# A change to a kernel

A Trainium2 kernel in Tile for eight cores. Each change is traced through the code before it is run; then its result is given, and at the end why.

## The inputs

From the reference program:

~~~python
D_MODEL = 1024
BATCH = 1
SEQ = 1024
DEPTH = 1
MEM_LEN = 256
HG_HEADS = 4
HG_DK = 128
HG_DV = 128
HG_WIDTH = HG_HEADS * HG_DV
HG_CHUNK = 64
SG_GROUPS = 4
SG_DIM = 128
SG_WIDTH = SG_GROUPS * SG_DIM
SG_CHUNK = 128
MIX_WIDTH = HG_WIDTH + SG_WIDTH
IN_WIDTH = 4 * HG_WIDTH + 2 * SG_WIDTH
X_HEADS = 4
X_HEAD_DIM = D_MODEL // X_HEADS
D_FF = 2816
ALPHA = (2.0 * DEPTH) ** 0.25
BETA = (8.0 * DEPTH) ** -0.25
LN_EPS = 1e-5
kernel_name = "hybrid_hgrn2_sgu_macaron_deepnorm"
_drawn_inputs = setup_float32
def setup_float32(seed: int = 0) -> dict:
    key = jax.random.key(0)
    ks = iter(jax.random.split(key, 48))
    L = DEPTH
    def nrm(shape, scale):
        return jax.random.normal(next(ks), shape, jnp.float32) * scale
    def gain(shape):
        return 1.0 + nrm(shape, 0.05)
    def bias(shape):
        return nrm(shape, 0.01)
    d_in = D_MODEL ** -0.5
    f_in = D_FF ** -0.5
    return {
        "x": nrm((BATCH, SEQ, D_MODEL), 1.0),
        "mem": nrm((BATCH, MEM_LEN, D_MODEL), 1.0),
        "ffn1_w_gate": nrm((L, D_MODEL, D_FF), d_in),
        "ffn1_w_up": nrm((L, D_MODEL, D_FF), d_in),
        "ffn1_w_down": nrm((L, D_FF, D_MODEL), f_in * BETA),
        "ln1_g": gain((L, D_MODEL)),
        "ln1_b": bias((L, D_MODEL)),
        "w_in": nrm((L, D_MODEL, IN_WIDTH), d_in),
        "hg_lb_logits": nrm((DEPTH + 1, HG_HEADS, HG_DK), 0.5),
        "hg_norm_g": gain((L, HG_DV)),
        "sg_ln_g": gain((L, SG_GROUPS, SG_DIM)),
        "sg_ln_b": bias((L, SG_GROUPS, SG_DIM)),
        "sg_w_s": nrm((L, SG_GROUPS, SG_CHUNK, SG_CHUNK), SG_CHUNK ** -0.5),
        "sg_b_s": gain((L, SG_GROUPS, SG_CHUNK)),
        "w_out": nrm((L, MIX_WIDTH, D_MODEL), (MIX_WIDTH ** -0.5) * BETA),
        "ln2_g": gain((L, D_MODEL)),
        "ln2_b": bias((L, D_MODEL)),
        "mem_ln_g": gain((L, D_MODEL)),
        "mem_ln_b": bias((L, D_MODEL)),
        "xa_w_q": nrm((L, D_MODEL, D_MODEL), d_in),
        "xa_w_k": nrm((L, D_MODEL, D_MODEL), d_in),
        "xa_w_v": nrm((L, D_MODEL, D_MODEL), d_in * BETA),
        "xa_w_o": nrm((L, D_MODEL, D_MODEL), d_in * BETA),
        "ln3_g": gain((L, D_MODEL)),
        "ln3_b": bias((L, D_MODEL)),
        "ffn2_w_gate": nrm((L, D_MODEL, D_FF), d_in),
        "ffn2_w_up": nrm((L, D_MODEL, D_FF), d_in),
        "ffn2_w_down": nrm((L, D_FF, D_MODEL), f_in * BETA),
        "ln4_g": gain((L, D_MODEL)),
        "ln4_b": bias((L, D_MODEL)),
    }
def setup_float32(seed=0):
    import zlib
    import numpy as np
    out = dict(_drawn_inputs(seed))
    spreads = {}
    factors = {'ln1_b': 4.805,
     'hg_norm_g': 5.016,
     'sg_ln_g': 7.085,
     'sg_ln_b': 30.206,
     'sg_b_s': 5.238,
     'ln2_b': 5.637,
     'mem_ln_g': 8.0,
     'mem_ln_b': 41.0,
     'ln3_b': 5.657,
     'ln4_b': 5.86}
    for name, (base, spread) in spreads.items():
        noise = np.random.default_rng([zlib.crc32(name.encode()), seed]).standard_normal(out[name].shape)
        drawn = base * np.exp(spread * noise) if base else spread * noise
        out[name] = __import__('jax').numpy.asarray(drawn.astype(out[name].dtype))
    for name, factor in factors.items():
        out[name] = (out[name] * factor).astype(out[name].dtype)
    return out
def setup_inputs():
    return {k: jnp.asarray(v).astype(jnp.bfloat16) for k, v in setup_float32(0).items()}
~~~

## The kernel

This version passes the check below. Parts that the changes do not touch are left out, as marked.

~~~python
import numpy as np
from concourse import bass, mybir
from concourse.libnrt import PhysicalAddress, get_dma_mask_from_physical, logical_to_physical_core_id
F32 = mybir.dt.float32
BF16 = mybir.dt.bfloat16
U16 = mybir.dt.uint16
AF = mybir.ActivationFunctionType
OP = mybir.AluOpType
AX = mybir.AxisListType
P = 128
KB = 8
KORD = (4, 5, 6, 0, 7, 1, 2, 3)
D = 1024
ALPHA = 2.0 ** 0.25
EPS = 1e-5
EPS_R = EPS / (ALPHA * ALPHA)
BIG = 1e34
def input_shard_spec():
    tok2 = ("core_a", "core_b")
    all8 = ("core_a", "core_b", "hbm")
    return {
        "x": (None, tok2, None),
# ... lines 23 to 31 left out
def kernel(tc, ins, outs):
    nc = tc.nc
    V, A, T, G, S = nc.vector, nc.scalar, nc.tensor, nc.gpsimd, nc.sync
    out = outs[0]
    before = np.zeros((8 * P, 8), np.float32)
# ... lines 37 to 40 left out
    with ExitStack() as st:
        cst = st.enter_context(tc.tile_pool(name="cst", bufs=1))
        wp = st.enter_context(tc.tile_pool(name="wp", bufs=10))
        act = st.enter_context(tc.tile_pool(name="act", bufs=1))
        rot = st.enter_context(tc.tile_pool(name="rot", bufs=2))
        pmm = st.enter_context(tc.tile_pool(name="pmm", bufs=4, space=bass.MemoryType.PSUM))
        py = st.enter_context(tc.tile_pool(name="py", bufs=1, space=bass.MemoryType.PSUM))
        ptr = st.enter_context(tc.tile_pool(name="ptr", bufs=2, space=bass.MemoryType.PSUM))
        def mm_bank(shape, dt=F32):
            return pmm.tile(shape, dt, tag="mm", name="mm")
        def tr_bank(shape):
            return ptr.tile(shape, BF16, tag="tr", name="tr")
        def ybank():
            return [py.tile([P, 512], F32, tag=f"y{h}", name=f"y{h}") for h in range(2)]
        COLS = ((0, 512), (512, 896), (896, 1024))
        def ypieces(y, z):
            return [y[0][:], y[1][:, 0:384], z[:, 0:P]]
        fz = cst.tile([P, 512], BF16, name="fz")
        V.memset(fz[:], 0.0)
        def fill(n):
            ps = mm_bank([P, 512])
            for i in range(n):
                m = T.matmul(ps[:], lhsT=fz[:, 0:P], rhs=fz[:], start=True, stop=True)
                if i == 0:
                    tc.keep_in_program_order(m)
        part_mine = act.tile([P, D], BF16, name="part_mine")
        part_recv = act.tile([P, D], BF16, name="part_recv")
        kv_mine = act.tile([P, 512], BF16, name="kv_mine")
        kv_all = act.tile([P, 8, 512], BF16, name="kv_all")
        be_mine = act.tile([P, 4], F32, name="be_mine")
        be_all = act.tile([P, 8, 4], F32, name="be_all")
        st_mine = act.tile([P, 512], BF16, name="st_mine")
        st_all = act.tile([P, 8, 512], BF16, name="st_all")
        o_mine = act.tile([P, D], BF16, name="o_mine")
        o_all = act.tile([P, 7, D], BF16, name="o_all")
        cc = st.enter_context(tc.collective(
            replica_groups=[list(range(8))],
            shared_outs=[part_recv[:], kv_all[:], be_all[:], st_all[:], o_all[:]], sems=14))
        s_part, s_kv, s_be, s_st, s_h3, s_part2, *s_o = cc.sems
        region = [None]
        def order(*engines):
            if region[0] is not None:
                region[0].__exit__(None, None, None)
            region[0] = tc.manual_schedule(engines=set(engines)) if engines else None
            if engines:
                region[0].__enter__()
        PE, ACT, DVE, POOL = (mybir.EngineType.PE, mybir.EngineType.Activation, mybir.EngineType.DVE,
                              mybir.EngineType.Pool)
        order(PE)
        xin = [act.tile([P, D], BF16, tag="tmp", bufs=8, name="xin") for _ in range(2)]
# ... lines 91 to 94 left out
        issued, depth = [], 3
        def load(out, in_):
            d = S.dma_start(out=out, in_=in_)
            if len(issued) >= depth:
                tc.add_manual_dep(d.ins, issued[-depth].ins.name, mybir.DependencyInfo(
                    mybir.DependencyClass.Sync, mybir.DependencyReason.DATA), reason="pace")
            issued.append(d)
        def wtile():
            return wp.tile([P, 4096], BF16, tag="w", name="w")
        wg, wu, wd = ins["ffn1_w_gate"], ins["ffn1_w_up"], ins["ffn1_w_down"]
        f1_gu = []
        for p in range(6):
# ... lines 107 to 109 left out
            for j, w in enumerate((wg, wu)):
                for k0, k1 in (((0, 4), (4, 8)) if p == 0 else ((0, 8),)):
                    load(out=tv[:, j, k0:k1, 0:n],
                         in_=w[0, k0 * P:k1 * P, p * 256:p * 256 + n].rearrange("(k p) n -> p k n", p=P))
            f1_gu.append(tv)
            if p == 2:
                memt = act.tile([P, 2, D], BF16, tag="m6", name="memt")
                load(out=memt[:], in_=ins["mem"][0].rearrange("(b p) d -> p b d", p=P))
        def load_rows(w, r0, nb):
            t = wtile()
            tv = t[:].rearrange("p (b n) -> p b n", b=4)
            for b0 in range(0, nb, 2):
                b1 = min(b0 + 2, nb)
                load(out=tv[:, b0:b1, :],
                     in_=w[r0 + b0 * P:r0 + b1 * P, :].rearrange("(b p) n -> p b n", p=P))
            return tv
        def load_cols(w, c0, n):
            t = wtile()
            tv = t[:].rearrange("p (k n) -> p k n", k=KB)
            for k0 in (0, 4):
                load(out=tv[:, k0:k0 + 4, 0:n],
                     in_=w[k0 * P:(k0 + 4) * P, c0:c0 + n].rearrange("(k p) n -> p k n", p=P))
            return tv
# ... lines 133 to 137 left out
        sgw = act.tile([P, 4, P], BF16, name="sgw")
# ... lines 139 to 143 left out
        w_v = load_cols(w_in, 2560, 512)
        w_u = load_cols(w_in, 2048, 512)
        w_g = load_cols(w_in, 1536, 512)
        w_o = [load_rows(ins["w_out"][0], b * 512, 4) for b in range(2)]
        depth = 2
        w_xq = [load_cols(ins["xa_w_q"][0], b * 512, 512) for b in range(2)]
        depth = 3
        w_xo = [load_rows(ins["xa_w_o"][0], b * 512, 4) for b in range(2)]
        f2 = []
# ... lines 153 to 157 left out
        ident = cst.tile([P, P], BF16, name="ident")
        G.memset(ident[:], 0.0)
        G.affine_select(out=ident[:], in_=ident[:], compare_op=OP.not_equal, fill=1.0, base=0,
                        pattern=[[-1, P]], channel_multiplier=1)
        tri = cst.tile([P, P], BF16, name="tri")
        G.memset(tri[:], 1.0)
        G.affine_select(out=tri[:], in_=tri[:], compare_op=OP.is_ge, fill=0.0, base=0,
                        pattern=[[1, P]], channel_multiplier=-1)
        ones = cst.tile([P, P], BF16, name="ones")
        G.memset(ones[:], 1.0)
        epsr = cst.tile([P, 2], F32, name="epsr")
        G.memset(epsr[:], EPS_R)
        mhalf = cst.tile([P, 4], F32, name="mhalf")
        G.memset(mhalf[:], -0.5)
        segm = cst.tile([P, 4, P], F32, name="segm")
        G.memset(segm[:], 1.0)
        G.memset(segm[:, :, 0:1], 0.0)
        rows = cst.tile([P, P], BF16, name="rows")
        G.memset(rows[:], 0.0)
# ... lines 177 to 193 left out
        bsb = act.tile([P, 4, P], BF16, name="bsb")
        G.dma_start(out=bsb[:].rearrange("p g c -> p (g c)"),
                    in_=ins["sg_b_s"][0].rearrange("g c -> (g c)").unsqueeze(0).to_broadcast([P, 512]))
        ln4r = cst.tile([1, 2, D], BF16, name="ln4r")
        G.dma_start(out=ln4r[:, 0, :], in_=ins["ln4_g"][0:1, :])
        G.dma_start(out=ln4r[:, 1, :], in_=ins["ln4_b"][0:1, :])
        ln4 = cst.tile([P, 2, D], BF16, name="ln4")
        pid_g = G.partition_id()
        bef = cst.tile([P, 8], F32, name="bef")
        G.dma_start(out=bef[:], in_=before_t[bass.ds(pid_g * P, P), :])
        xT = act.tile([P, KB, 256], BF16, tag="x4", name="xT")
# ... lines 205 to 207 left out
        for b in range(2):
            for hf in range(2):
# ... lines 210 to 214 left out
                else:
                    A.copy(out=xT[:, 4:8, bass.ds(off_a[1 - b] * P, P)], in_=tp[:])
            fill(2)
        def ln_stats(y, eps):
            stt = rot.tile([P, 3, 6], F32, tag="bst", name="bst")
            for i, t in enumerate(y):
                V.bn_stats(out=stt[:, i, :], in_=t)
            mv = rot.tile([P, 2], F32, tag="mv", name="mv")
            V.bn_aggr(out=mv[:], in_=stt[:, 0:len(y), :].rearrange("p a b -> p (a b)"))
            rs = rot.tile([P, 2], F32, tag="rs", name="rs")
            V.tensor_scalar(out=mv[:, 1:2], in0=mv[:, 1:2], scalar1=eps, scalar2=None, op0=OP.add)
            G.tensor_tensor(out=rs[:, 0:1], in0=mv[:, 1:2], in1=mhalf[:, 0:1], op=OP.pow)
            G.tensor_scalar(out=rs[:, 1:2], in0=mv[:, 0:1], scalar1=rs[:, 0:1], scalar2=-1.0,
                            op0=OP.mult, op1=OP.mult)
            return mv, rs
        def ln_norm(y, mv, rs):
            n = rot.tile([P, D], BF16, tag="nrm", bufs=3, name="nrm")
            c = 512
            for t in y[1:]:
                w = t.shape[-1]
                V.tensor_scalar(out=n[:, c:c + w], in0=t, scalar1=mv[:, 0:1], scalar2=rs[:, 0:1],
                                op0=OP.subtract, op1=OP.mult)
                c += w
            A.activation(out=n[:, 0:512], in_=y[0], func=AF.Identity, scale=rs[:, 0:1], bias=rs[:, 1:2])
            return n
        def ln_out(n, gn, bn, dst, c0=0, dve=True):
            for hf in (1, 0):
                tp = tr_bank([P, 4, P])
                for k in range(4):
                    kk = hf * 4 + k
                    T.transpose(tp[:, k, :], n[:, kk * P:(kk + 1) * P], ident[:])
                for k in range(4):
                    kk = hf * 4 + k
                    if hf == 0 or not dve:
                        A.activation(out=dst[:, kk, c0:c0 + P], in_=tp[:, k, :], func=AF.Identity,
                                     scale=pc(gn, kk), bias=pc(bn, kk))
                    else:
                        V.tensor_scalar(out=dst[:, kk, c0:c0 + P], in0=tp[:, k, :], scalar1=pc(gn, kk),
                                        scalar2=pc(bn, kk), op0=OP.mult, op1=OP.add)
        def ln_T(y, eps, gn, bn, dst, which):
            n = ln_norm(y, *ln_stats(y, eps))
            fill(5)
            bc = []
            for hf in range(2):
                ps = mm_bank([P, 512])
                m = T.matmul(ps[:], lhsT=ones[0:1, :], rhs=ln4r[:, which, hf * 512:hf * 512 + 512], start=True, stop=True)
                tc.keep_in_program_order(m)
                bc.append(ps)
            fill(2)
            ln_out(n, gn, bn, dst)
            for hf in range(2):
                A.copy(out=ln4[:, which, hf * 512:hf * 512 + 512], in_=bc[hf][:])
        hT = act.tile([P, 11, 256], BF16, tag="h7", name="hT")
        h1T = act.tile([P, KB, P], BF16, tag="hres", bufs=2, name="h1T")
        mT = act.tile([P, KB, 256], BF16, name="mT")
        mem_n = []
        for p in range(6):
            if p == 3:
                order(PE, ACT, DVE)
                prm = cst.tile([P, P], F32, name="prm")
                tp = tr_bank([P, 4, P])
                T.transpose(tp[:, 0, :], rows[:], ident[:])
                V.tensor_copy(out=prm[:], in_=tp[:, 0, :])
                def pc(nm, i):
                    return prm[:, col[nm] + i:col[nm] + i + 1]
            if p in (3, 4):
                my = [memt[:, p - 3, 0:512], memt[:, p - 3, 512:1024]]
                mem_n.append(ln_norm(my, *ln_stats(my, EPS)))
            if p > 3:
                ln_out(mem_n[p - 4], "mem_ln_g", "mem_ln_b", mT, (p - 4) * P)
            nb = 2 if p < 5 else 1
            gp = mm_bank([P, 2, 256])
            up = mm_bank([P, 2, 256])
            for dst, j in ((gp, 0), (up, 1)):
                for b in range(nb):
# ... lines 290 to 292 left out
            sg = rot.tile([P, 2, 256], F32, tag="sg", name="sg")
# ... lines 294 to 296 left out
        kt = act.tile([P, 4, 4, P], BF16, tag="m6", name="kt")
        sc = act.tile([P, 4, P], BF16, name="sc")
        G.memset(kt[:], 0.0)
        G.memset(sc[:], 0.0)
        lb = cst.tile([P, 3, 4], F32, name="lb")
        lo = col["hg_lb_logits"]
        V.tensor_tensor(out=lb[:, 1, :], in0=prm[:, lo + 4:lo + 8], in1=prm[:, lo:lo + 4], op=OP.subtract)
        A.activation(out=lb[:, 2, :], in_=lb[:, 1, :], func=AF.Exp)
        V.tensor_scalar(out=lb[:, 2, :], in0=lb[:, 2, :], scalar1=1.0, scalar2=None, op0=OP.add)
        V.reciprocal(out=lb[:, 0, :], in_=lb[:, 2, :])
        V.tensor_scalar(out=lb[:, 1, :], in0=lb[:, 0, :], scalar1=-1.0, scalar2=1.0, op0=OP.mult, op1=OP.add)
        V.tensor_scalar(out=lb[:, 2, :], in0=lb[:, 1, :], scalar1=-1.0, scalar2=None, op0=OP.mult)
        sgl = act.tile([P, 4], F32, name="sgl")
        V.tensor_scalar(out=sgl[:], in0=prm[:, col["sg_ln_g"]:col["sg_ln_g"] + 4], scalar1=1.0 / ALPHA, scalar2=None,
                        op0=OP.mult)
        def ffn1_down(dst, hf, c0, first, last):
            for b in range(11):
                T.matmul(dst[:], lhsT=hT[:, b, c0:c0 + P], rhs=f1_d[b // 4][:, b % 4, hf * 512:hf * 512 + 512],
                         start=(first and b == 0), stop=(last and b == 10), skip_group_check=True)
        for hf in range(2):
# ... lines 317 to 320 left out
            else:
                V.tensor_copy(out=part_mine[:, 512:1024], in_=yp[:])
        def to_partner(dst, src, sem):
            for arm in tc.SwitchCoreId([POOL], n=128):
                me = arm.pa.phys
                pa = PhysicalAddress.from_phys(me ^ 1)
                cc.remote_dma(dst, src, remote_sem=sem, pid=pa.pnc, routing_id=pa.rid,
                              dma_engine_mask=get_dma_mask_from_physical(me, me ^ 1))
            cc.wait_inc(sem, 16, acquire=[dst])
        to_partner(part_recv[:], part_mine[:], s_part)
        def residual(dst, c0, c1, src, t0):
            for kk in range(c0 // P, c1 // P):
                T.matmul(dst[:, kk * P - c0:(kk + 1) * P - c0], lhsT=src[:, kk, t0:t0 + P], rhs=ident[:],
                         start=(kk == c0 // P), stop=False, skip_group_check=True)
        def own(dst, c0, c1):
            for b in range(11):
                T.matmul(dst, lhsT=hT[:, b, P:2 * P], rhs=f1_d[b // 4][:, b % 4, c0:c1],
                         start=False, stop=False, skip_group_check=True)
        def add_part(dst, c0, c1):
            T.matmul(dst, lhsT=ident[:], rhs=part_recv[:, c0:c1], start=False, stop=True, skip_group_check=True)
# ... lines 341 to 350 left out
        n1 = ln_norm(y, *ln_stats(y, EPS_R))
        kvp = mm_bank([P, 512])
        for k in range(KB):
            T.matmul(kvp[:, 0:256], lhsT=wkvv[:, 0, k, :], rhs=mT[:, k, :], start=(k == 0), stop=(k == KB - 1))
        for mb in range(2):
            for k in range(KB):
                T.matmul(kvp[:, 256 + mb * P:256 + (mb + 1) * P], lhsT=mT[:, k, mb * P:(mb + 1) * P],
                         rhs=wkvv[:, 1, k, :], start=(k == 0), stop=(k == KB - 1))
        wT = act.tile([P, 4, P], BF16, name="wT")
        tp = tr_bank([P, 4, P])
        for g in range(4):
            T.transpose(tp[:, g, :], sgw[:, g, :], ident[:])
        V.tensor_tensor(out=wT[:], in0=tp[:], in1=tri[:].unsqueeze(1).to_broadcast([P, 4, P]), op=OP.mult)
        fill(3)
        ln_out(n1, "ln1_g", "ln1_b", h1T)
        A.copy(out=kv_mine[:], in_=kvp[:])
        inc = cc.remote_dma_broadcast_einops(kv_all[:], kv_mine[:], remote_sem=s_kv, repeat="R p f -> S p R f")
        cc.wait_inc(s_kv, inc, acquire=[kv_all[:]])
        def proj_T_h(ps, w, src, heads):
            for h in heads:
                for k in KORD:
                    T.matmul(ps[:, h, :], lhsT=w[:, k, h * P:(h + 1) * P], rhs=src[:, k, :],
                             start=(k == KORD[0]), stop=(k == KORD[-1]))
        def proj_T(w, src):
            ps = mm_bank([P, 4, P])
            proj_T_h(ps, w, src, range(4))
            return ps
# ... lines 378 to 390 left out
        def out_part(dst, c0, c1, w, src, kks, last):
            for kk in kks:
                T.matmul(dst, lhsT=src[:, kk, :], rhs=w[kk // 4][:, kk % 4, c0:c1],
                         start=False, stop=(last and kk == kks[-1]), skip_group_check=True)
        def proj_tok(w, src):
            ps = mm_bank([P, 512])
            for k in range(KB):
                T.matmul(ps[:], lhsT=src[:, k, :], rhs=w[:, k, :], start=(k == 0), stop=(k == KB - 1))
            return ps
        order(PE, ACT, DVE, POOL)
        sig = act.tile([P, 4, P], F32, tag="tmp", bufs=8, name="sig")
        lf = act.tile([P, 4, P], F32, tag="tmp", bufs=8, name="lf")
        kk_ = act.tile([P, 4, P], F32, name="kk_")
        bcs = act.tile([P, 4, P], F32, name="bcs")
        iv = act.tile([P, 512], BF16, name="iv")
        dke = act.tile([P, 4, P], F32, tag="tmp", bufs=8, name="dke")
        kdT = act.tile([P, 4, P], BF16, name="kdT")
        bm_ = act.tile([P, 4, 4, 32], F32, tag="tmp", bufs=8, name="bm_")
        es = [act.tile([P, 4, P], F32, tag="ke", bufs=4, name="ke") for _ in range(4)]
        eb = act.tile([P, 4, P], F32, tag="tmp", bufs=8, name="eb")
        qh = act.tile([P, 4, P], BF16, name="qh")
        qt = act.tile([P, 4, P], BF16, name="qt")
        kd = act.tile([P, 4, P], BF16, name="kd")
        vg = act.tile([P, 4, P], F32, tag="tmp", bufs=8, name="vg")
        uT = act.tile([P, 4, P], F32, tag="tmp", bufs=8, name="uT")
# ... lines 416 to 420 left out
        sgb = act.tile([P, 4, P], F32, name="sgb")
        for g in range(4):
            V.scalar_tensor_tensor(out=sgb[:, g, :], in0=rp[:, g, :], scalar=pc("sg_ln_b", g), in1=bsb[:, g, :],
                                   op0=OP.mult, op1=OP.add)
        ivp = proj_tok(w_iv, h1T)
        qp = proj_T(w_q, h1T)
        vp = proj_tok(w_v, h1T)
        A.activation(out=sig[:], in_=fp[:], func=AF.Tanh, scale=0.5)
        V.tensor_scalar(out=sig[:], in0=sig[:], scalar1=0.5, scalar2=0.5, op0=OP.mult, op1=OP.add)
        for hh in range(2):
            hs = slice(2 * hh, 2 * hh + 2)
# ... lines 432 to 443 left out
        V.tensor_copy(out=be_mine[:], in_=bcs[:, :, P - 1])
        inc = cc.remote_dma_broadcast_einops(be_all[:], be_mine[:], remote_sem=s_be, repeat="R p f -> S p R f")
        cc.wait_inc(s_be, inc, acquire=[be_all[:]])
        b4 = bcs[:].rearrange("p h (i t) -> p h i t", t=32)
        mid = bcs[:, :, 15:P:32]
        def ke_sub(E, i):
            n = 32 * (i + 1)
            E.tensor_tensor(out=es[i][:, :, 0:n], in0=bcs[:, :, 0:n], in1=mid[:, :, i:i + 1].to_broadcast([P, 4, n]),
                            op=OP.subtract)
        def ke_exp(i):
            n = 32 * (i + 1)
            A.activation(out=es[i][:, :, 0:n], in_=es[i][:, :, 0:n], func=AF.Exp, scale=-1.0)
        def ke_mul(i):
            n = 32 * (i + 1)
            V.scalar_tensor_tensor(out=kt[:, i, :, 0:n], in0=es[i][:, :, 0:n], scalar=BIG, in1=kk_[:, :, 0:n],
                                   op0=OP.min, op1=OP.mult)
        ke_sub(V, 3)
        ke_sub(V, 2)
        G.tensor_tensor(out=bm_[:], in0=b4, in1=mid.unsqueeze(3).to_broadcast([P, 4, 4, 32]), op=OP.subtract)
        ke_sub(G, 1)
        ke_sub(G, 0)
        for hh in range(2):
            hs = slice(2 * hh, 2 * hh + 2)
            for h in (2 * hh, 2 * hh + 1):
                A.activation(out=dke[:, h, :], in_=bcs[:, h, :], func=AF.Exp, scale=-1.0, bias=bcs[:, h, P - 1:P])
            V.tensor_tensor(out=kdT[:, hs, :], in0=dke[:, hs, :], in1=kk_[:, hs, :], op=OP.mult)
        tp = tr_bank([P, 4, P])
        for h in range(4):
            T.transpose(tp[:, h, :], kdT[:, h, :], ident[:])
        A.activation(out=bm_[:], in_=bm_[:], func=AF.Exp)
        A.activation(out=eb[:], in_=bcs[:], func=AF.Exp)
        A.copy(out=iv[:], in_=ivp[:])
        ke_exp(3)
# ... lines 477 to 479 left out
        V.scalar_tensor_tensor(out=qt[:], in0=bm_[:].rearrange("p h i t -> p h (i t)"), scalar=BIG, in1=qp[:],
                               op0=OP.min, op1=OP.mult)
        V.tensor_copy(out=kd[:], in_=tp[:])
        V.tensor_tensor(out=qh[:], in0=eb[:], in1=qp[:], op=OP.mult)
# ... lines 484 to 487 left out
        uu = mm_bank([P, 4, P])
        proj_T_h(uu, w_u, h1T, (0, 1))
        upp = mm_bank([P, 4, P])
        for h in range(4):
            T.matmul(upp[:, h, :], lhsT=kd[:, h, :], rhs=iv[:, h * P:(h + 1) * P], start=True, stop=True)
        A.copy(out=st_mine[:], in_=upp[:].rearrange("p h d -> p (h d)"))
        A.activation(out=vg[:], in_=vp[:].rearrange("p (g c) -> p g c", g=4), func=AF.Gelu_apprx_tanh)
        inc = cc.remote_dma_broadcast_einops(st_all[:], st_mine[:], remote_sem=s_st, repeat="R p f -> S p R f")
        cc.wait_inc(s_st, inc, acquire=[st_all[:]])
        proj_T_h(uu, w_u, h1T, (2, 3))
        A.activation(out=uT[:], in_=uu[:], func=AF.Gelu_apprx_tanh)
        gp = proj_tok(w_g, h1T)
        scp = mm_bank([P, 4, P])
        for h in range(4):
            for i in range(4):
                T.matmul(scp[:, h, 32 * i:32 * i + 32], lhsT=kt[:, i, h, :], rhs=qt[:, h, 32 * i:32 * i + 32],
                         start=True, stop=True)
        bmk = act.tile([P, 8, 4], F32, name="bmk")
        sfx = act.tile([P, 8, 4], F32, name="sfx")
        G.tensor_tensor(out=bmk[:], in0=be_all[:], in1=bef[:].unsqueeze(2).to_broadcast([P, 8, 4]), op=OP.mult)
        G.tensor_copy(out=sfx[:, 6, :], in_=bmk[:, 7, :])
        for c in range(5, -1, -1):
            G.tensor_tensor(out=sfx[:, c, :], in0=sfx[:, c + 1, :], in1=bmk[:, c + 1, :], op=OP.add)
        vst = act.tile([P, 4, 6], F32, name="vst")
        vmv = act.tile([P, 4, 2], F32, name="vmv")
# ... lines 513 to 516 left out
        vrs = act.tile([P, 4], F32, name="vrs")
        V.tensor_scalar(out=vrs[:], in0=vmv[:, :, 1], scalar1=EPS, scalar2=None, op0=OP.add)
        G.tensor_tensor(out=vrs[:], in0=vrs[:], in1=mhalf[:], op=OP.pow)
        V.copy_predicated(out=sc[:], mask=tri[:].bitcast(U16).unsqueeze(1).to_broadcast([P, 4, P]), data=scp[:])
        ub = act.tile([P, 4, P], F32, tag="tmp", bufs=8, name="ub")
        G.tensor_tensor(out=ub[:], in0=uT[:], in1=sgb[:], op=OP.mult)
        ug = act.tile([P, 4, P], F32, tag="tmp", bufs=8, name="ug")
        for g in range(4):
            A.activation(out=ug[:, g, :], in_=uT[:, g, :], func=AF.Copy, scale=sgl[:, g:g + 1])
        vn = act.tile([P, 4, P], BF16, name="vn")
# ... lines 527 to 529 left out
        gt = act.tile([P, 512], F32, tag="tmp", bufs=8, name="gt")
        A.activation(out=gt[:], in_=gp[:], func=AF.Tanh, scale=0.5)
        wgt = act.tile([P, 8, 4], F32, name="wgt")
        A.activation(out=wgt[:, 0:7, :], in_=sfx[:, 0:7, :], func=AF.Exp)
        V.tensor_tensor(out=wgt[:, 0:7, :], in0=wgt[:, 0:7, :], in1=bef[:, 0:7].unsqueeze(2).to_broadcast([P, 7, 4]),
                        op=OP.mult)
        sp = mm_bank([P, 4, P])
        for g in range(4):
            T.matmul(sp[:, g, :], lhsT=vn[:, g, :], rhs=wT[:, g, :], start=True, stop=True)
# ... lines 539 to 542 left out
        mixT = act.tile([P, 8, P], BF16, name="mixT")
        V.tensor_tensor(out=ug[:], in0=sp[:], in1=ug[:], op=OP.mult)
        V.scalar_tensor_tensor(out=mixT[:, 4:8, :], in0=ub[:], scalar=1.0 / ALPHA, in1=ug[:], op0=OP.mult, op1=OP.add)
        us = act.tile([P, 7, 4, P], BF16, tag="h7", name="us")
        gs_ = act.tile([P, 4, P], F32, tag="tmp", bufs=8, name="gs_")
        n_us = 0
        for pr_ in range(2):
            for c in range(7):
                for h in (2 * pr_, 2 * pr_ + 1):
                    src = st_all[:, c, h * P:(h + 1) * P]
                    e = "AVGAVAVGAVAVAVVGAVAVAGVAVAVA"[n_us]
                    n_us += 1
                    if e == "G":
                        G.tensor_scalar(out=us[:, c, h, :], in0=src, scalar1=wgt[:, c, h:h + 1], scalar2=None,
                                        op0=OP.mult)
                    elif e == "A":
                        A.activation(out=us[:, c, h, :], in_=src, func=AF.Copy, scale=wgt[:, c, h:h + 1])
                    else:
                        V.tensor_scalar(out=us[:, c, h, :], in0=src, scalar1=wgt[:, c, h:h + 1], scalar2=None,
                                        op0=OP.mult)
        V.scalar_tensor_tensor(out=gs_[:].rearrange("p h d -> p (h d)"), in0=gt[:], scalar=1.0, in1=gp[:],
                               op0=OP.add, op1=OP.mult)
        sq = act.tile([P, 4, P], F32, tag="tmp", bufs=8, name="sq")
        ss = act.tile([P, 4], F32, name="ss")
        rr = act.tile([P, 4], F32, name="rr")
        og = act.tile([P, 4, P], F32, tag="tmp", bufs=8, name="og")
        oa = act.tile([P, 4, P], BF16, name="oa")
        for pr_ in range(2):
# ... lines 571 to 577 left out
            V.tensor_tensor(out=og[:, hs, :], in0=ops[pr_][:], in1=gs_[:, hs, :], op=OP.mult)
            V.tensor_scalar(out=rr[:, hs], in0=ss[:, hs], scalar1=1.0 / P, scalar2=EPS, op0=OP.mult, op1=OP.add)
            G.tensor_tensor(out=rr[:, hs], in0=rr[:, hs], in1=mhalf[:, hs], op=OP.pow)
        for i in range(2):
            out_part(yb[i][:, 0:COLS[i][1] - COLS[i][0]], *COLS[i], w_o, mixT, (4, 5, 6, 7), False)
        for pr_ in range(2):
            hs = slice(2 * pr_, 2 * pr_ + 2)
            for h in (2 * pr_, 2 * pr_ + 1):
# ... lines 586 to 591 left out
        def out_last(yb, w, src, kks, done):
            z = mm_bank([P, 512])
            y = ypieces(yb, z)
            for i in range(2):
                out_part(y[i], *COLS[i], w, src, kks, True)
            residual(y[2], *COLS[2], done, 0)
            out_part(y[2], *COLS[2], w, src, range(KB), True)
            return y
        y = out_last(yb, w_o, mixT, (0, 1, 2, 3), h1T)
        h2T = act.tile([P, KB, P], BF16, tag="hres", bufs=2, name="h2T")
        ln_T(y, EPS_R, "ln2_g", "ln2_b", h2T, 0)
        order(PE, ACT, DVE)
        qT = act.tile([P, 8, P], BF16, tag="tmp", bufs=8, name="qT")
        mx = act.tile([P, 4], F32, name="mx")
        sm = act.tile([P, 4], F32, name="sm")
        pr = act.tile([P, 4, 256], BF16, tag="tmp", bufs=8, name="pr")
        pn = act.tile([P, 4, 256], BF16, tag="tmp", bufs=8, name="pn")
        pT = act.tile([P, 4, 2, P], BF16, tag="tmp", bufs=8, name="pT")
        oT = act.tile([P, 8, P], BF16, tag="tmp", bufs=8, name="oT")
        def q_head(h):
            ps = mm_bank([P, 2, P])
            for e in range(2):
                j = 2 * (h % 2) + e
                for k in KORD:
                    T.matmul(ps[:, e, :], lhsT=w_xq[h // 2][:, k, j * P:(j + 1) * P], rhs=h2T[:, k, :],
                             start=(k == KORD[0]), stop=(k == KORD[-1]))
            A.activation(out=qT[:, 2 * h:2 * h + 2, :], in_=ps[:], func=AF.Copy, scale=1.0 / 16)
        def score(h):
            ps = mm_bank([P, 256])
            for e in range(2):
                T.matmul(ps[:], lhsT=qT[:, 2 * h + e, :], rhs=kv_all[:, 2 * h + e, 0:256], start=(e == 0), stop=(e == 1))
            V.tensor_reduce(out=mx[:, h:h + 1], in_=ps[:], axis=AX.X, op=OP.max, negate=True)
            return ps
        def soft(h, ps):
            A.activation(out=pr[:, h, :], in_=ps[:], func=AF.Exp, bias=mx[:, h:h + 1], accum_out=sm[:, h:h + 1])
        def norm(h):
            V.reciprocal(out=sm[:, h:h + 1], in_=sm[:, h:h + 1])
            V.tensor_scalar(out=pn[:, h, :], in0=pr[:, h, :], scalar1=sm[:, h:h + 1], scalar2=1.0 / ALPHA,
                            op0=OP.mult, op1=OP.mult)
        def p_trans(h):
            tp = tr_bank([P, 2, P])
            for mb in range(2):
                T.transpose(tp[:, mb, :], pn[:, h, mb * P:(mb + 1) * P], ident[:])
            V.tensor_copy(out=pT[:, h], in_=tp[:])
        def pv(h):
            ps = mm_bank([P, 2, P])
            for e in range(2):
                for mb in range(2):
                    T.matmul(ps[:, e, :], lhsT=kv_all[:, 2 * h + e, 256 + mb * P:256 + (mb + 1) * P],
                             rhs=pT[:, h, mb, :], start=(mb == 0), stop=(mb == 1))
            A.copy(out=oT[:, 2 * h:2 * h + 2, :], in_=ps[:])
# ... lines 643 to 672 left out
        h3T = act.tile([P, KB, P], BF16, tag="hres", bufs=2, name="h3T")
# ... lines 674 to 677 left out
        h2f = act.tile([P, 11, 256], BF16, tag="h7", name="h2f")
        def gate_up(i, src, c0):
# ... lines 680 to 690 left out
            sg = rot.tile([P, 4, P], F32, tag="sg", name="sg")
# ... lines 692 to 695 left out
        def down(dst, c0, c1, t0, first):
            for b in range(11):
                T.matmul(dst, lhsT=h2f[:, b, t0:t0 + P], rhs=f2_d[b // 4][:, b % 4, c0:c1],
                         start=(first and b == 0), stop=(first and b == 10), skip_group_check=True)
# ... lines 700 to 711 left out
        A.activation(out=epsr[:, 1:2], in_=epsr[:, 0:1], func=AF.Sqrt)
# ... lines 713 to 720 left out
        stt = rot.tile([P, 3, 6], F32, tag="bst", name="bst")
        for i in range(3):
            V.bn_stats(out=stt[:, i, :], in_=y[i])
        mv = rot.tile([P, 2], F32, tag="mv", name="mv")
        V.bn_aggr(out=mv[:], in_=stt[:].rearrange("p a b -> p (a b)"))
        rs = rot.tile([P, 2], F32, tag="rs", name="rs")
        A.activation(out=rs[:, 0:1], in_=mv[:, 1:2], func=AF.Sqrt, bias=epsr[:, 0:1])
        of = act.tile([P, D], F32, tag="x4", name="of")
        def centre(c0, c1):
            for i, (p0, p1) in enumerate(COLS):
                a, b = max(c0, p0), min(c1, p1)
                if a < b:
                    V.scalar_tensor_tensor(out=of[:, a:b], in0=y[i][:, a - p0:b - p0], scalar=mv[:, 0:1],
                                           in1=ln4[:, 0, a:b], op0=OP.subtract, op1=OP.mult)
        def scale(c0, c1):
            V.scalar_tensor_tensor(out=o_mine[:, c0:c1], in0=of[:, c0:c1], scalar=rs[:, 1:2], in1=ln4[:, 1, c0:c1],
                                   op0=OP.mult, op1=OP.add)
        centre(0, 256)
        V.reciprocal(out=rs[:, 1:2], in_=rs[:, 0:1])
# ... lines 740 to 747 left out
        for arm in tc.SwitchCoreId([POOL], n=512):
            me, rank = arm.pa.phys, arm.logical % 8
            def phys(r):
                return logical_to_physical_core_id(arm.logical - rank + r, arm.node_id_4)
            if rank == 0:
                for hf in range(4):
                    for gi, (a, b) in enumerate(groups):
                        total = sum(bin(get_dma_mask_from_physical(phys(r), me)).count("1") for r in range(a, b))
                        cc.wait_inc(s_o[2 * hf + gi], total, acquire=[o_all[:, a - 1:b - 1, pieces[hf]]])
            else:
                pa = PhysicalAddress.from_phys(phys(0))
# ... lines 759 to 772 left out
~~~

## The check

Each version is built for the chip and then run in the instruction-level simulator with its race detector on. The run must end, and the outputs must be finite and agree with the reference within bounds. A version can fail by a data race, a semaphore race, a deadlock, NaN or inf, wrong values, a read of memory that it has not written, or a refusal by the build. The simulator fills memory that was never written with NaN and refuses most reads of bytes that still belong to an earlier tile. Tile gives a tile its slot at its first write; tiles of one tag take their slots in the order in which the code first writes them, while other ready work may be reordered; a deadlock over slots is found when the kernel is built. The race detector takes semaphore waits and drains, with what follows from them, as order. Queue order serves between TensorE's matmuls and transposes, except in the row-tile case below; on another engine it does not order a compute instruction's write after an earlier compute instruction's read, whatever the distance. It also counts as data races, when nothing orders them, two engines on one PSUM bank and 32-partition quadrant, reads included; two matmuls from different row tiles of one tiling mode into one bank and quadrant; and two Pool instructions in which different Q7 cores both read or both write the same 16 partitions, the cores being counted from each operand's start partition. A wait on an engine's compute instruction covers its earlier compute instructions. Most reads of SBUF or PSUM bytes last written under another tensor's name are refused, padding included.

## Change 1, to the kernel above

~~~diff
--- before.py
+++ after.py
@@ -69,14 +69,14 @@
         kv_all = act.tile([P, 8, 512], BF16, name="kv_all")
         be_mine = act.tile([P, 4], F32, name="be_mine")
         be_all = act.tile([P, 8, 4], F32, name="be_all")
-        st_mine = act.tile([P, 512], BF16, name="st_mine")
-        st_all = act.tile([P, 8, 512], BF16, name="st_all")
+        st_mine = act.tile([P, 2, 256], BF16, name="st_mine")
+        st_all = [act.tile([P, 8, 256], BF16, name=f"st_all{i}") for i in range(2)]
         o_mine = act.tile([P, D], BF16, name="o_mine")
         o_all = act.tile([P, 7, D], BF16, name="o_all")
         cc = st.enter_context(tc.collective(
             replica_groups=[list(range(8))],
-            shared_outs=[part_recv[:], kv_all[:], be_all[:], st_all[:], o_all[:]], sems=14))
-        s_part, s_kv, s_be, s_st, s_h3, s_part2, *s_o = cc.sems
+            shared_outs=[part_recv[:], kv_all[:], be_all[:], st_all[0][:], st_all[1][:], o_all[:]], sems=15))
+        s_part, s_kv, s_be, s_st0, s_st1, s_h3, s_part2, *s_o = cc.sems
         region = [None]
         def order(*engines):
             if region[0] is not None:
@@ -112,7 +112,7 @@
                     load(out=tv[:, j, k0:k1, 0:n],
                          in_=w[0, k0 * P:k1 * P, p * 256:p * 256 + n].rearrange("(k p) n -> p k n", p=P))
             f1_gu.append(tv)
-            if p == 2:
+            if p == 1:
                 memt = act.tile([P, 2, D], BF16, tag="m6", name="memt")
                 load(out=memt[:], in_=ins["mem"][0].rearrange("(b p) d -> p b d", p=P))
         def load_rows(w, r0, nb):
@@ -141,11 +141,11 @@
         w_f = load_cols(w_in, 512, 512)
         w_iv = load_cols(w_in, 1024, 512)
         w_q = load_cols(w_in, 0, 512)
+        depth = 2
         w_v = load_cols(w_in, 2560, 512)
         w_u = load_cols(w_in, 2048, 512)
         w_g = load_cols(w_in, 1536, 512)
         w_o = [load_rows(ins["w_out"][0], b * 512, 4) for b in range(2)]
-        depth = 2
         w_xq = [load_cols(ins["xa_w_q"][0], b * 512, 512) for b in range(2)]
         depth = 3
         w_xo = [load_rows(ins["xa_w_o"][0], b * 512, 4) for b in range(2)]
@@ -169,7 +169,10 @@
         G.memset(epsr[:], EPS_R)
         mhalf = cst.tile([P, 4], F32, name="mhalf")
         G.memset(mhalf[:], -0.5)
-        segm = cst.tile([P, 4, P], F32, name="segm")
+        segc = cst.tile([P, 4, 8], F32, name="segc")
+        G.memset(segc[:], 1.0)
+        G.memset(segc[:, :, 0:1], 0.0)
+        segm = cst.tile([P, 4, P], BF16, name="segm")
         G.memset(segm[:], 1.0)
         G.memset(segm[:, :, 0:1], 0.0)
         rows = cst.tile([P, P], BF16, name="rows")
@@ -215,7 +218,7 @@
                 else:
                     A.copy(out=xT[:, 4:8, bass.ds(off_a[1 - b] * P, P)], in_=tp[:])
             fill(2)
-        def ln_stats(y, eps):
+        def ln_stats(y, eps, between=None):
             stt = rot.tile([P, 3, 6], F32, tag="bst", name="bst")
             for i, t in enumerate(y):
                 V.bn_stats(out=stt[:, i, :], in_=t)
@@ -224,7 +227,9 @@
             rs = rot.tile([P, 2], F32, tag="rs", name="rs")
             V.tensor_scalar(out=mv[:, 1:2], in0=mv[:, 1:2], scalar1=eps, scalar2=None, op0=OP.add)
             G.tensor_tensor(out=rs[:, 0:1], in0=mv[:, 1:2], in1=mhalf[:, 0:1], op=OP.pow)
-            G.tensor_scalar(out=rs[:, 1:2], in0=mv[:, 0:1], scalar1=rs[:, 0:1], scalar2=-1.0,
+            if between is not None:
+                between()
+            V.tensor_scalar(out=rs[:, 1:2], in0=mv[:, 0:1], scalar1=rs[:, 0:1], scalar2=-1.0,
                             op0=OP.mult, op1=OP.mult)
             return mv, rs
         def ln_norm(y, mv, rs):
@@ -253,14 +258,13 @@
                                         scalar2=pc(bn, kk), op0=OP.mult, op1=OP.add)
         def ln_T(y, eps, gn, bn, dst, which):
             n = ln_norm(y, *ln_stats(y, eps))
-            fill(5)
+            fill(6)
             bc = []
             for hf in range(2):
                 ps = mm_bank([P, 512])
                 m = T.matmul(ps[:], lhsT=ones[0:1, :], rhs=ln4r[:, which, hf * 512:hf * 512 + 512], start=True, stop=True)
                 tc.keep_in_program_order(m)
                 bc.append(ps)
-            fill(2)
             ln_out(n, gn, bn, dst)
             for hf in range(2):
                 A.copy(out=ln4[:, which, hf * 512:hf * 512 + 512], in_=bc[hf][:])
@@ -269,7 +273,7 @@
         mT = act.tile([P, KB, 256], BF16, name="mT")
         mem_n = []
         for p in range(6):
-            if p == 3:
+            if p == 2:
                 order(PE, ACT, DVE)
                 prm = cst.tile([P, P], F32, name="prm")
                 tp = tr_bank([P, 4, P])
@@ -277,11 +281,11 @@
                 V.tensor_copy(out=prm[:], in_=tp[:, 0, :])
                 def pc(nm, i):
                     return prm[:, col[nm] + i:col[nm] + i + 1]
+            if p in (2, 3):
+                my = [memt[:, p - 2, 0:512], memt[:, p - 2, 512:1024]]
+                mem_n.append(ln_norm(my, *ln_stats(my, EPS)))
             if p in (3, 4):
-                my = [memt[:, p - 3, 0:512], memt[:, p - 3, 512:1024]]
-                mem_n.append(ln_norm(my, *ln_stats(my, EPS)))
-            if p > 3:
-                ln_out(mem_n[p - 4], "mem_ln_g", "mem_ln_b", mT, (p - 4) * P)
+                ln_out(mem_n[p - 3], "mem_ln_g", "mem_ln_b", mT, (p - 3) * P)
             nb = 2 if p < 5 else 1
             gp = mm_bank([P, 2, 256])
             up = mm_bank([P, 2, 256])
@@ -348,7 +352,13 @@
         add_part(y[1], *COLS[1])
         own(y[2], *COLS[2])
         add_part(y[2], *COLS[2])
-        n1 = ln_norm(y, *ln_stats(y, EPS_R))
+        wT = act.tile([P, 4, P], BF16, name="wT")
+        tp = tr_bank([P, 4, P])
+        for g in range(4):
+            T.transpose(tp[:, g, :], sgw[:, g, :], ident[:])
+        mv1, rs1 = ln_stats(y, EPS_R, lambda: V.tensor_tensor(
+            out=wT[:], in0=tp[:], in1=tri[:].unsqueeze(1).to_broadcast([P, 4, P]), op=OP.mult))
+        n1 = ln_norm(y, mv1, rs1)
         kvp = mm_bank([P, 512])
         for k in range(KB):
             T.matmul(kvp[:, 0:256], lhsT=wkvv[:, 0, k, :], rhs=mT[:, k, :], start=(k == 0), stop=(k == KB - 1))
@@ -356,16 +366,8 @@
             for k in range(KB):
                 T.matmul(kvp[:, 256 + mb * P:256 + (mb + 1) * P], lhsT=mT[:, k, mb * P:(mb + 1) * P],
                          rhs=wkvv[:, 1, k, :], start=(k == 0), stop=(k == KB - 1))
-        wT = act.tile([P, 4, P], BF16, name="wT")
-        tp = tr_bank([P, 4, P])
-        for g in range(4):
-            T.transpose(tp[:, g, :], sgw[:, g, :], ident[:])
-        V.tensor_tensor(out=wT[:], in0=tp[:], in1=tri[:].unsqueeze(1).to_broadcast([P, 4, P]), op=OP.mult)
-        fill(3)
         ln_out(n1, "ln1_g", "ln1_b", h1T)
         A.copy(out=kv_mine[:], in_=kvp[:])
-        inc = cc.remote_dma_broadcast_einops(kv_all[:], kv_mine[:], remote_sem=s_kv, repeat="R p f -> S p R f")
-        cc.wait_inc(s_kv, inc, acquire=[kv_all[:]])
         def proj_T_h(ps, w, src, heads):
             for h in heads:
                 for k in KORD:
@@ -424,7 +426,6 @@
                                    op0=OP.mult, op1=OP.add)
         ivp = proj_tok(w_iv, h1T)
         qp = proj_T(w_q, h1T)
-        vp = proj_tok(w_v, h1T)
         A.activation(out=sig[:], in_=fp[:], func=AF.Tanh, scale=0.5)
         V.tensor_scalar(out=sig[:], in0=sig[:], scalar1=0.5, scalar2=0.5, op0=OP.mult, op1=OP.add)
         for hh in range(2):
@@ -467,33 +468,52 @@
             for h in (2 * hh, 2 * hh + 1):
                 A.activation(out=dke[:, h, :], in_=bcs[:, h, :], func=AF.Exp, scale=-1.0, bias=bcs[:, h, P - 1:P])
             V.tensor_tensor(out=kdT[:, hs, :], in0=dke[:, hs, :], in1=kk_[:, hs, :], op=OP.mult)
-        tp = tr_bank([P, 4, P])
+        A.copy(out=iv[:], in_=ivp[:])
+        vp = mm_bank([P, 512])
+        for k0 in (0, 4):
+            hs = slice(k0 // 2, k0 // 2 + 2)
+            for k in range(k0, k0 + 4):
+                T.matmul(vp[:], lhsT=h1T[:, k, :], rhs=w_v[:, k, :], start=(k == 0), stop=(k == KB - 1))
+            tp = tr_bank([P, 2, P])
+            for h in (k0 // 2, k0 // 2 + 1):
+                T.transpose(tp[:, h % 2, :], kdT[:, h, :], ident[:])
+            V.tensor_copy(out=kd[:, hs, :], in_=tp[:])
+        uu = mm_bank([P, 4, P])
+        proj_T_h(uu, w_u, h1T, (0,))
+        upp = mm_bank([P, 4, P])
         for h in range(4):
-            T.transpose(tp[:, h, :], kdT[:, h, :], ident[:])
+            T.matmul(upp[:, h, :], lhsT=kd[:, h, :], rhs=iv[:, h * P:(h + 1) * P], start=True, stop=True)
         A.activation(out=bm_[:], in_=bm_[:], func=AF.Exp)
         A.activation(out=eb[:], in_=bcs[:], func=AF.Exp)
-        A.copy(out=iv[:], in_=ivp[:])
+        for i, sem in enumerate((s_st0, s_st1)):
+            A.copy(out=st_mine[:, i, :], in_=upp[:, 2 * i:2 * i + 2, :].rearrange("p h d -> p (h d)"))
+            inc = cc.remote_dma_broadcast_einops(st_all[i][:], st_mine[:, i, :], remote_sem=sem, repeat="R p f -> S p R f")
+            cc.wait_inc(sem, inc, acquire=[st_all[i][:]])
+        inc = cc.remote_dma_broadcast_einops(kv_all[:], kv_mine[:], remote_sem=s_kv, repeat="R p f -> S p R f")
+        cc.wait_inc(s_kv, inc, acquire=[kv_all[:]])
         ke_exp(3)
         ke_exp(2)
         ke_exp(1)
         ke_exp(0)
         V.scalar_tensor_tensor(out=qt[:], in0=bm_[:].rearrange("p h i t -> p h (i t)"), scalar=BIG, in1=qp[:],
                                op0=OP.min, op1=OP.mult)
-        V.tensor_copy(out=kd[:], in_=tp[:])
         V.tensor_tensor(out=qh[:], in0=eb[:], in1=qp[:], op=OP.mult)
         ke_mul(3)
         ke_mul(2)
         ke_mul(1)
         ke_mul(0)
-        uu = mm_bank([P, 4, P])
-        proj_T_h(uu, w_u, h1T, (0, 1))
-        upp = mm_bank([P, 4, P])
-        for h in range(4):
-            T.matmul(upp[:, h, :], lhsT=kd[:, h, :], rhs=iv[:, h * P:(h + 1) * P], start=True, stop=True)
-        A.copy(out=st_mine[:], in_=upp[:].rearrange("p h d -> p (h d)"))
+        bmk = act.tile([P, 4, 8], F32, name="bmk")
+        pre = act.tile([P, 4, 8], F32, name="pre")
+        wgt = act.tile([P, 4, 8], F32, name="wgt")
+        V.tensor_tensor(out=bmk[:], in0=be_all[:].rearrange("p c h -> p h c"),
+                        in1=bef[:].unsqueeze(1).to_broadcast([P, 4, 8]), op=OP.mult)
+        V.tensor_tensor_scan(out=pre[:].rearrange("p h c -> p (h c)"), data0=segc[:].rearrange("p h c -> p (h c)"),
+                             data1=bmk[:].rearrange("p h c -> p (h c)"), initial=0.0, op0=OP.mult, op1=OP.add)
+        V.tensor_tensor(out=pre[:], in0=pre[:, :, 7:8].to_broadcast([P, 4, 8]), in1=pre[:], op=OP.subtract)
+        A.activation(out=wgt[:], in_=pre[:], func=AF.Exp)
+        V.tensor_tensor(out=wgt[:], in0=wgt[:], in1=bef[:].unsqueeze(1).to_broadcast([P, 4, 8]), op=OP.mult)
         A.activation(out=vg[:], in_=vp[:].rearrange("p (g c) -> p g c", g=4), func=AF.Gelu_apprx_tanh)
-        inc = cc.remote_dma_broadcast_einops(st_all[:], st_mine[:], remote_sem=s_st, repeat="R p f -> S p R f")
-        cc.wait_inc(s_st, inc, acquire=[st_all[:]])
+        proj_T_h(uu, w_u, h1T, (1, 2, 3))
         proj_T_h(uu, w_u, h1T, (2, 3))
         A.activation(out=uT[:], in_=uu[:], func=AF.Gelu_apprx_tanh)
         gp = proj_tok(w_g, h1T)
@@ -502,12 +522,6 @@
             for i in range(4):
                 T.matmul(scp[:, h, 32 * i:32 * i + 32], lhsT=kt[:, i, h, :], rhs=qt[:, h, 32 * i:32 * i + 32],
                          start=True, stop=True)
-        bmk = act.tile([P, 8, 4], F32, name="bmk")
-        sfx = act.tile([P, 8, 4], F32, name="sfx")
-        G.tensor_tensor(out=bmk[:], in0=be_all[:], in1=bef[:].unsqueeze(2).to_broadcast([P, 8, 4]), op=OP.mult)
-        G.tensor_copy(out=sfx[:, 6, :], in_=bmk[:, 7, :])
-        for c in range(5, -1, -1):
-            G.tensor_tensor(out=sfx[:, c, :], in0=sfx[:, c + 1, :], in1=bmk[:, c + 1, :], op=OP.add)
         vst = act.tile([P, 4, 6], F32, name="vst")
         vmv = act.tile([P, 4, 2], F32, name="vmv")
         for g in range(4):
@@ -529,10 +543,6 @@
                             op0=OP.subtract, op1=OP.mult)
         gt = act.tile([P, 512], F32, tag="tmp", bufs=8, name="gt")
         A.activation(out=gt[:], in_=gp[:], func=AF.Tanh, scale=0.5)
-        wgt = act.tile([P, 8, 4], F32, name="wgt")
-        A.activation(out=wgt[:, 0:7, :], in_=sfx[:, 0:7, :], func=AF.Exp)
-        V.tensor_tensor(out=wgt[:, 0:7, :], in0=wgt[:, 0:7, :], in1=bef[:, 0:7].unsqueeze(2).to_broadcast([P, 7, 4]),
-                        op=OP.mult)
         sp = mm_bank([P, 4, P])
         for g in range(4):
             T.matmul(sp[:, g, :], lhsT=vn[:, g, :], rhs=wT[:, g, :], start=True, stop=True)
@@ -549,16 +559,16 @@
         for pr_ in range(2):
             for c in range(7):
                 for h in (2 * pr_, 2 * pr_ + 1):
-                    src = st_all[:, c, h * P:(h + 1) * P]
+                    src = st_all[pr_][:, c, (h % 2) * P:(h % 2 + 1) * P]
                     e = "AVGAVAVGAVAVAVVGAVAVAGVAVAVA"[n_us]
                     n_us += 1
                     if e == "G":
-                        G.tensor_scalar(out=us[:, c, h, :], in0=src, scalar1=wgt[:, c, h:h + 1], scalar2=None,
+                        G.tensor_scalar(out=us[:, c, h, :], in0=src, scalar1=wgt[:, h, c:c + 1], scalar2=None,
                                         op0=OP.mult)
                     elif e == "A":
-                        A.activation(out=us[:, c, h, :], in_=src, func=AF.Copy, scale=wgt[:, c, h:h + 1])
+                        A.activation(out=us[:, c, h, :], in_=src, func=AF.Copy, scale=wgt[:, h, c:c + 1])
                     else:
-                        V.tensor_scalar(out=us[:, c, h, :], in0=src, scalar1=wgt[:, c, h:h + 1], scalar2=None,
+                        V.tensor_scalar(out=us[:, c, h, :], in0=src, scalar1=wgt[:, h, c:c + 1], scalar2=None,
                                         op0=OP.mult)
         V.scalar_tensor_tensor(out=gs_[:].rearrange("p h d -> p (h d)"), in0=gt[:], scalar=1.0, in1=gp[:],
                                op0=OP.add, op1=OP.mult)
@@ -578,6 +588,7 @@
             V.tensor_tensor(out=og[:, hs, :], in0=ops[pr_][:], in1=gs_[:, hs, :], op=OP.mult)
             V.tensor_scalar(out=rr[:, hs], in0=ss[:, hs], scalar1=1.0 / P, scalar2=EPS, op0=OP.mult, op1=OP.add)
             G.tensor_tensor(out=rr[:, hs], in0=rr[:, hs], in1=mhalf[:, hs], op=OP.pow)
+        A.activation(out=epsr[:, 1:2], in_=epsr[:, 0:1], func=AF.Exp)
         for i in range(2):
             out_part(yb[i][:, 0:COLS[i][1] - COLS[i][0]], *COLS[i], w_o, mixT, (4, 5, 6, 7), False)
         for pr_ in range(2):
~~~

### Trace

1. Hunks in order.
 - Collective tiles: `st_mine` becomes [P,2,256]; `st_all` becomes two [P,8,256] tiles; `sems` goes 14 to 15, with `s_st0, s_st1`.
 - `memt` loads at p == 1.
 - `depth = 2` starts before `w_v`.
 - New `segc`; `segm` turns BF16.
 - `ln_stats` gains `between`, and the `rs[:, 1:2]` op moves from G to V.
 - `ln_T`: fill(5) and fill(2) become fill(6).
 - Memory norm and `ln_out` move one p earlier.
 - `wT` moves before `n1`; fill(3) goes; the kv broadcast moves down.
 - `vp` is interleaved with the `kdT` transposes; `uu`, `upp`, `iv`, `kd` are reordered; the state broadcast is in two halves.
 - Suffix sums move to DVE with a scan, in layout [P,4,8].
 - `proj_T_h(uu, ..., (1, 2, 3))` is followed by the kept `(2, 3)`.
 - `us` takes new indices; an extra Exp writes `epsr[:, 1:2]`.

2. Semaphores. Seven names precede `*s_o`, so 15 - 7 = 8 remain; formerly 14 - 6 = 8. The last phase indexes `s_o[2 * hf + gi]` with hf up to 3; two groups give a largest index of 7, which fits. Each half has its own semaphore, so no increment of `s_st1` can meet the wait on `s_st0`.

3. `st_all` tiles carry no tag, only `name=f"st_all{i}"`. Do they share one slot of the bufs=1 pool? The names differ, and untagged tiles in the printed code are each told apart by name, while tiles that rotate (`xin`, `ke`) carry an explicit tag. Distinct names give distinct slots under that reading; what the builder does with a name when the tag is absent is not printed, so a small doubt stays. Bytes: 2 x 8 x 256 x 2 = 8192 per partition, as before; `segm` falls from 2048 to 1024 and `segc` adds 128. Space shrinks.

4. State halves. i = 0: `upp[:, 0:2, :]` goes to `st_mine[:, 0, :]`, 256 columns, broadcast to `st_all[0]`. i = 1: heads 2 and 3 to `st_all[1]`. Reading: pr_ = 0, h = 1 takes columns 128:256 of `st_all[0]`; pr_ = 1, h = 2 takes 0:128 of `st_all[1]`; h = 3 takes 128:256. These agree. ACT writes `st_mine[:, 1, :]` while the first broadcast may read `[:, 0, :]`: disjoint bytes. Each `acquire` names the tile its readers use.

5. Collective order. Could a wait on Pool block another core's send? Each core sends st0 before waiting st0, then st1, then kv. The ACT copies for st1 need only `upp`, with nothing from Pool after the st0 wait. ACT's `bm_` Exp needs Pool's subtract, issued before the sends. `kv_mine` was written well before by `A.copy(out=kv_mine[:], in_=kvp[:])`, and `kv_all` is first read in `score`, after its wait. No cycle.

6. PSUM slots of `mm` (4). The `fp` and `rp` allocations are in left-out lines, but their readers are printed. Take fp, rp, ivp, qp as the four. `vp` takes the slot freed by the sig Tanh or by the sgb ops; `uu` takes the other; `upp` needs `ivp` freed by `A.copy(out=iv[:], in_=ivp[:])`, which now stands ahead of it on ACT behind the dke Exps. Those Exps need `bcs` only. `gp` takes `upp`'s slot after the st_mine copies; `scp` takes `qp`'s after `qh`; `sp` follows `vp`'s release by `vg`. In the ACT order, `wgt` Exp precedes `vg`; it waits on DVE's `pre`, hence on `be_all`, whose send depends on neither `vg` nor PE's later work. No slot deadlock appears.

7. `vp` loop. k0 = 0: k = 0..3, start at 0; transposes of heads 0 and 1 into a `tr` bank; copy to `kd[:, 0:2, :]`. k0 = 4: k = 4..7, stop at 7; heads 2 and 3 via `h % 2` = 0, 1; copy to `kd[:, 2:4, :]`. Does a transpose disturb the open `vp` group? The Trainium skill's PSUM page confines a clear to the bank written; `tr` is another bank. DVE has both `kdT` products before the copies, so PE and DVE advance. `kd` and `iv` are written before `upp` reads them.

8. Doubled heads. `uu` head 0 is done, then heads 1, 2, 3, then 2 and 3 again. Does the repeat double the sum? `start=(k == KORD[0])` is true at k = 4 for each head, so the bits are cleared and the first product overwrites; the other seven add. The clear over the bank touches bits, not data, so heads 0 and 1 keep finished values. Both passes precede the uT read, and PE writes land in issue order. The repeat costs time and gives the same numbers.

9. Scan. For head h, `segc[:, h, 0]` = 0 resets, the other seven are 1, so `pre[h, c]` is the sum of bmk over 0..c. The subtraction gives the sum over c+1..7. The old recursion had sfx[6] = bmk[7] and sfx[c] = sfx[c+1] + bmk[c+1]: equal. c = 6 gives bmk[7]. Terms at or past the own core are zeroed by `bef`; rounding of total minus prefix is fp32-small.
 The subtraction is in place: `out=pre[:]` with in0 a broadcast of `pre[:, :, 7:8]`. Does writing spoil in0? Element (h, 7) is overwritten only by the head's last element, after its reads, and the next head reads another address. The VectorE page gives fp32 `tensor_tensor` mode 1x only, so no split halves break the ascending order. It holds.

10. Legality and writers. `be_all` is viewed as [P,4,8] with steps 1 and 4; all operands are SBUF fp32. `segc` is written by two Pool memsets before use. `wgt` columns 0..6 are used as `wgt[:, h, c:c + 1]`; all eight are written. BF16 `segm` enters a scan in left-out lines; 0 and 1 are exact there, and the stream is converted to fp32. That scan itself is unseen.

11. `between`. The lambda runs inside `ln_stats` at once, so `tp` is still the sgw transpose bank. DVE: add eps, wT, then rs. PE issues the four transposes ahead, needing `sgw` and `ident` only. One PSUM input, `tri` in SBUF. `rs[:, 0:1]` from Pool feeds the DVE op through Tile's semaphores. ACT's normalising op reads `rs[:, 1:2]` after it.

12. Memory norm. The `memt` load now precedes the p = 2 weights, and reads at p = 2 and 3 use `memt[:, 0]` and `memt[:, 1]`. `mem_n[0]` goes out at p = 3 to column 0, `mem_n[1]` at p = 4 to column 128. `pc` and `prm` are defined at p = 2, before the first `ln_out`. `nrm` has three buffers. `kt` takes the m6 slot after the reads. Pacing with depth 2 waits on earlier loads only.

13. `ln_T`: z, one fill bank and two `bc` banks make four, within the pool. The Exp into `epsr[:, 1:2]` reads column 0, which stays EPS_R; column 1 is later rewritten by Sqrt on the same engine, with Tile ordering the writes, and column 0 alone serves as bias.

14. Weighing. No fault followed to failure. The riskiest new access is the in-place broadcast subtraction on `pre`, closed by the ascending fp32 1x order of step 9; next is the untagged `st_all` pair. The doubled `(2, 3)` is waste closed by `start=(k == KORD[0])`. The expectation is that the version runs to the end with matching values.

Verdict before the run: it passes the check (chance of passing: 84 in 100).

### Result

The version passed the check.

## Why change 1 passed

A near version deadlocked:

~~~text
concourse.bass_interp.DeadlockException: Deadlock detected!
Tile mm_1046 (needed by I-1047, InstMatmult from kernel.py::484) is waiting for a slot of tag 'mm' (without tag= or offset=, a tile's tag is its name) of pool 'pmm' (bufs=4); all of that tag's slots are held by mm_1020, mm_1037, mm_950, mm_959.
Tile w_220 (needed by I-221, InstDMACopy from kernel.py::97) is waiting for a slot of tag 'w' (without tag= or offset=, a tile's tag is its name) of pool 'wp' (bufs=10); all of that tag's slots are held by w_190, w_193, w_196, w_199, w_202, w_205, w_208, w_211, w_214, w_217.
[cut]
~~~

From that version to this one:

~~~diff
--- before.py
+++ after.py
@@ -469,4 +469,5 @@
                 A.activation(out=dke[:, h, :], in_=bcs[:, h, :], func=AF.Exp, scale=-1.0, bias=bcs[:, h, P - 1:P])
             V.tensor_tensor(out=kdT[:, hs, :], in0=dke[:, hs, :], in1=kk_[:, hs, :], op=OP.mult)
+        A.copy(out=iv[:], in_=ivp[:])
         vp = mm_bank([P, 512])
         for k0 in (0, 4):
@@ -483,5 +484,4 @@
         for h in range(4):
             T.matmul(upp[:, h, :], lhsT=kd[:, h, :], rhs=iv[:, h * P:(h + 1) * P], start=True, stop=True)
-        A.copy(out=iv[:], in_=ivp[:])
         A.activation(out=bm_[:], in_=bm_[:], func=AF.Exp)
         A.activation(out=eb[:], in_=bcs[:], func=AF.Exp)
~~~

The tightest place is the four-slot `mm` tag of `pmm` around the moved `vp`, `uu` and `upp`. In the passing version `A.copy(out=iv[:], in_=ivp[:])` stands before `vp = mm_bank([P, 512])`. It is the printed reader that empties `ivp`, and the matmuls into `upp` read its result through `rhs=iv[:, h * P:(h + 1) * P]`. So `iv` is written and the bank of `ivp` can be released before `upp` takes its slot.

The near version has the same copy after that loop. The loop reads `iv` ahead of its writer in the code, so the copy, ordered behind that read, cannot free `ivp`, while the loop's first matmul needs a fifth `mm` bank. The message fits: `mm_1046`, needed by `I-1047, InstMatmult`, waits while `mm_1020`, `mm_1037`, `mm_950` and `mm_959` hold all four slots. By the hunk header `-483,5`, line 484 of the near version is the matmul into `upp`, so `mm_1046` is `upp`. The gaps in the numbers match the instructions between the allocations: `mm_1037` is `uu`, `mm_1020` is `vp`, and `mm_950` and `mm_959` are `ivp` and `qp`; `qp` is still read later by `qt` and `qh`. The second line, `w_220` behind ten `w` tiles, is likely a consequence: stalled matmuls keep their weights.

The rule comes from the message: a tile waits until a slot of its tag is free. Tile finds this while building, so nothing reaches a chip.

The trace in hindsight. The forecast was right. Step 6 decided it: it named the need for `ivp` to be freed by the `iv` copy before `upp` takes its slot, and noted that on ACT the copy stands behind the `dke` Exps, which need `bcs` only; step 7 adds that `iv` is written before `upp` reads it. Step 14 nevertheless ranked the `pre` subtraction and the `st_all` names as riskiest and left this slot out.

One premise is false: step 5 treats `cc.wait_inc` as a wait that Pool executes. By default it only declares that the semaphore will gain a count and holds no engine; this core's later accesses to the `acquire` buffers wait. The step's conclusion, that there is no cycle, stands. The message settles step 3's doubt: "without tag= or offset=, a tile's tag is its name", so `st_all0` and `st_all1` are separate tags. Step 8 recounts: the repeated heads start with `start=(k == KORD[0])` and are rewritten, not doubled. Step 6 on `fp` and `rp`, and step 10 on the `segm` scan, rested partly on left-out lines.

To carry over. When PSUM allocations are moved among readers in a pool with few slots, check that the instruction that empties an old bank, and writes what the new matmul reads, stands in the code before that matmul.
